# A change to a kernel

A Trainium2 kernel in Tile. Each change is traced through the code before it is run; then its result is given, and at the end why.

## The inputs

From the reference program:

~~~python
D_MODEL = 1024
BATCH = 1
SEQ = 256
DEPTH = 2
GRID_W = 64
CTX_LEN = 256
N_MIXERS = 2
CHUNK = 64
EPS = 1e-6
N_ADA = 6
M_HEADS = 4
M_DV = D_MODEL // M_HEADS
M_DK = M_DV // 2
M_CONV = 3
M_QK = M_HEADS * M_DK
M_V = M_HEADS * M_DV
M_PROJ = 2 * M_QK + 2 * M_V + 4 * M_HEADS
H_HEADS = 8
H_DK = 128
H_DV = D_MODEL // H_HEADS
H_K = H_HEADS * H_DK
H_V = H_HEADS * H_DV
H_PROJ = 3 * H_K + 2 * H_V
N_EXPERTS = 16
N_GROUPS = 4
E_PER_GROUP = N_EXPERTS // N_GROUPS
TOP_K = 2
D_EXPERT = 512
N_MLSTM = (DEPTH + 1) // 2
N_HGRN = DEPTH // 2
kernel_name = 'hybrid_mlstm_hgrn2_moe_dit'
_drawn_inputs = setup_inputs
def setup_inputs(seed: int = 0) -> dict:
    key = jax.random.key(seed)
    ks = iter(jax.random.split(key, 32))
    f32 = jnp.float32
    def w(shape, fan_in, scale=1.0):
        return (scale * fan_in ** -0.5) * jax.random.normal(next(ks), shape, f32)
    def gain(shape):
        return 1.0 + 0.05 * jax.random.normal(next(ks), shape, f32)
    def small(shape, s=0.02):
        return s * jax.random.normal(next(ks), shape, f32)
    forget_base = jnp.linspace(3.0, 6.0, M_HEADS, dtype=f32)
    zeros_h = jnp.zeros((M_HEADS,), f32)
    gate_base = jnp.concatenate([zeros_h, forget_base, zeros_h, forget_base])
    return {
        'x': jax.random.normal(next(ks), (BATCH, SEQ, D_MODEL), f32),
        'c': jax.random.normal(next(ks), (BATCH, D_MODEL), f32),
        'ctx': jax.random.normal(next(ks), (BATCH, CTX_LEN, D_MODEL), f32),
        'c_ctx': jax.random.normal(next(ks), (D_MODEL,), f32),
        'ada_w': w((DEPTH, D_MODEL, N_ADA * D_MODEL), D_MODEL, 0.5),
        'ada_b': small((DEPTH, N_ADA * D_MODEL)),
        'norm_mix_g': gain((DEPTH, D_MODEL)),
        'norm_ffn_g': gain((DEPTH, D_MODEL)),
        'final_g': gain((D_MODEL,)),
        'm_w_in': w((N_MLSTM, D_MODEL, M_PROJ), D_MODEL),
        'm_conv_w': w((N_MLSTM, M_CONV, 2 * M_QK), M_CONV),
        'm_conv_b': small((N_MLSTM, 2 * M_QK)),
        'm_gate_b': gate_base + small((N_MLSTM, 4 * M_HEADS), 0.1),
        'm_head_g': gain((N_MLSTM, M_V)),
        'm_w_out': w((N_MLSTM, M_V, D_MODEL), M_V),
        'h_w_in': w((N_HGRN, D_MODEL, H_PROJ), D_MODEL),
        'h_lower_bounds': small((DEPTH, 2 * H_K), 0.1),
        'h_head_g': gain((N_HGRN, H_V)),
        'h_w_out': w((N_HGRN, H_V, D_MODEL), H_V),
        'router_w': w((D_MODEL, N_EXPERTS), D_MODEL),
        'router_bias': small((N_EXPERTS,), 0.01),
        'e_w_gate': w((DEPTH, N_EXPERTS, D_MODEL, D_EXPERT), D_MODEL),
        'e_w_up': w((DEPTH, N_EXPERTS, D_MODEL, D_EXPERT), D_MODEL),
        'e_w_down': w((DEPTH, N_EXPERTS, D_EXPERT, D_MODEL), D_EXPERT),
    }
def setup_inputs(seed=0):
    import zlib
    import numpy as np
    out = dict(_drawn_inputs(seed))
    spreads = {}
    factors = {'m_conv_b': 8.0, 'm_head_g': 3.044, 'h_lower_bounds': 8.0, 'h_head_g': 2.81}
    for name, (base, spread) in spreads.items():
        noise = np.random.default_rng([zlib.crc32(name.encode()), seed]).standard_normal(out[name].shape)
        drawn = base * np.exp(spread * noise) if base else spread * noise
        out[name] = __import__('jax').numpy.asarray(drawn.astype(out[name].dtype))
    for name, factor in factors.items():
        out[name] = (out[name] * factor).astype(out[name].dtype)
    return out
~~~

## The kernel

This version passes the check below. Parts that the changes do not touch are left out, as marked.

~~~python
import math
from contextlib import ExitStack
import concourse.bass as bass
import concourse.tile as tile
from concourse import mybir
from concourse.masks import make_identity
import concourse._compat as _compat
def _warn_once_fixed(msg, *args, **kwargs):
    kwargs.pop("level", None)
_compat.warn_once_per_call_stack = _warn_once_fixed
_compat.log.warn_once_per_call_stack = _warn_once_fixed
FT = mybir.dt.float32
FR = mybir.dt.float32r
I32 = mybir.dt.int32
U32 = mybir.dt.uint32
AF = mybir.ActivationFunctionType
OP = mybir.AluOpType
AX = mybir.AxisListType
ET = mybir.EngineType
PSUM = bass.MemoryType.PSUM
DRAM = bass.MemoryType.DRAM
D = 1024
KT = 8
NE = 16
EPS = 1e-6
NW = 4
SLOTS = dict(p=NW, x=2, y=1, z=2)
def view(t, off, dims):
    return bass.AP(tensor=t.tensor, offset=t.offset + off, ap=[list(t.ap[0])] + dims)
class Net:
    def __init__(self, tc, st):
        self.tc, self.nc = tc, tc.nc
        nc = self.nc
        self.const = st.enter_context(tc.tile_pool(name="const", bufs=1))
        self.wp = st.enter_context(tc.tile_pool(name="wp", bufs=NW))
        self.res = st.enter_context(tc.tile_pool(name="res", bufs=1))
        self.wk = st.enter_context(tc.tile_pool(name="wk", bufs=2))
        self.ps = st.enter_context(tc.tile_pool(name="ps", bufs=2, space=PSUM))
        self.dr = st.enter_context(tc.tile_pool(name="dr", bufs=1, space=DRAM))
        self.wx = {}
        self.plan, self.loaded, self.free = [], 0, 0
        self.queue, self.limit, self.later = [], None, []
        self.units, self.ready, self.la = [], [], 1
    def constants(self):
        nc = self.nc
        self.ident = self.const.tile([128, 128], FT, name="ident")
        make_identity(nc, self.ident)
        self.ones = self.const.tile([128, 128], FT, name="ones")
        nc.gpsimd.memset(self.ones, 1.0)
        self.upper = self.const.tile([128, 128], FT, name="upper")
        nc.gpsimd.affine_select(out=self.upper, in_=self.ones, pattern=[[1, 128]], compare_op=OP.is_gt,
                                fill=0.0, base=0, channel_multiplier=-1)
    def psum(self, tag, shape=(128, 512)):
        return self.ps.tile(list(shape), FT, name=tag, tag=tag, bufs={"mm": 4, "s": 2, "bc": 2}[tag])
    def add(self, key, src, shape, pool="p"):
        self.plan.append((key, src, shape, pool))
    def pump(self):
        while self.loaded < (len(self.plan) if self.limit is None else self.limit):
            key, src, shape, pool = self.plan[self.loaded]
            if pool != "p" and pool not in self.wx:
                return
            if sum(1 for e in self.plan[self.free:self.loaded] if e[3] == pool) >= SLOTS[pool]:
                return
            t = self.slot(pool)
            v = t[:, 0:shape[0] * shape[1]].rearrange("p (k n) -> p k n", k=shape[0])
            now, self.later = src + self.later, []
# ... lines 67 to 73 stand in the diff
            self.queue.append((key, v))
            self.loaded += 1
    def slot(self, pool):
        return (self.wp if pool == "p" else self.wx[pool]).tile([128, 4096], FT, name="w", tag="w")
    def take(self, key):
        self.pump()
        i = [q[0] for q in self.queue].index(key)
        return self.queue.pop(i)[1]
    def done(self, n=1):
        self.free += n
        self.pump()
    def unit(self):
        if not self.ready:
            self.prep_unit()
        u = self.ready.pop(0)
        while self.units and len(self.ready) < self.la:
            key = self.units[0][0]
            if key is not None and key != self.cur[0] and all(q[0] != key for q in self.queue):
                break
            self.prep_unit()
        return u
    cur = (None, None)
    alt = turn = False
    def prep_unit(self, pool=False):
        key, fn, last = self.units.pop(0)
        if key is not None and key != self.cur[0]:
            self.cur = (key, self.take(key))
        self.turn = not self.turn
        self.ready.append(self.split(fn(self.cur[1]), pool or self.alt and self.turn))
        if last:
            self.done()
    def add_units(self, key, views):
        for i, fn in enumerate(views):
            self.units.append((key, fn, i == len(views) - 1))
    def split(self, w, pool=False):
        nc = self.nc
        n = w.free_size()
        sp = self.sp[0]
        self.sp = self.sp[1:] + [sp]
        hi = sp.tile([128, n], FR, name="whi", tag="whi")
        lo = sp.tile([128, n], FR, name="wlo", tag="wlo")
        sh = lambda t: t.rearrange("p (a b) -> p a b", b=w.shape[-1])
        nc.scalar.activation(sh(hi), w, AF.Copy)
        if pool:
            nc.gpsimd.tensor_tensor(sh(lo), w, sh(hi).bitcast(FT), op=OP.subtract)
        else:
            nc.vector.tensor_tensor(sh(lo), w, sh(hi).bitcast(FT), op=OP.subtract)
        return sh(hi), sh(lo)
    def warm(self, n):
        p = self.psum("mm")
        for _ in range(n):
            self.nc.tensor.matmul(p, self.ident, self.ones[:, None, :].to_broadcast([128, 4, 128]), start=True, stop=True)
    def mm3(self, out, l, r, start, stop):
        mm = self.nc.tensor.matmul
        mm(out, l[0], r[0], start=start, stop=False)
        mm(out, l[0], r[1], start=False, stop=False)
        mm(out, l[1], r[0], start=False, stop=stop)
    ROWS = dict(c=0, nm=2, nf=4, cw=6, cb=9, mg=10, hg=11, lb=12)
    def vector_loads(self, c, c_ctx, norm_mix_g, norm_ffn_g, conv_w, conv_b, m_head_g, h_head_g, lower):
        nc, r = self.nc, self.ROWS
        self.nt = self.hp.tile([128, 4, D], FT, name="nt", tag="H")
        self.cols = self.const.tile([128, KT, 16], FT, name="cols")
        self.cT = self.const.tile([128, KT, 32], FT, name="cT")
        nc.vector.memset(self.cT, 0.0)
        self.R = self.nt[0:4, 0], self.nt[0:12, 2]
        for a, src in (("c", c_ctx[None, :]), (1, c), ("nm", norm_mix_g), ("nf", norm_ffn_g), ("cw", conv_w),
                       ("cb", conv_b), ("mg", m_head_g), ("hg", h_head_g),
                       ("lb", lower.rearrange("l (t c) -> (l t) c", t=2))):
            o = r.get(a, a)
            if a == "nf":
                yield
            R, o, eng = (self.R[0], o, nc.sync) if o < 4 else (self.R[1], o - 4, nc.gpsimd)
            eng.dma_start(R[o:o + src.shape[0]], src)
    def vectors(self, i):
        nc, R = self.nc, self.R[i]
        n = (4, 12)[i]
        p = self.psum("bc", [128, KT, n])
        for k in range(KT):
            nc.tensor.transpose(p[:, k], R[:, k * 128:(k + 1) * 128], self.ident[:n, :n])
        if i == 0:
# ... lines 154 to 177 left out
    def ada0(self, norm):
        nc, ab = self.nc, self.ab0
        G = self.G1[0] = self.const.tile([128, 2, KT], FT, name="G01")
        for a in range(4):
            p = self.psum("mm", [128, 128])
# ... lines 183 to 191 left out
            p = self.psum("mm", [128, 128])
# ... lines 193 to 208 left out
    def ada(self, l, g, ahead=None):
# ... lines 210 to 220 left out
        for a in range(4):
            p = self.psum("mm")
# ... lines 223 to 230 left out
        p = self.psum("s")
# ... lines 232 to 270 left out
    def normT(self, l, S, cols=False, dg=None):
# ... lines 272 to 278 left out
        if early:
            dg = t[:, 3, 0:512].rearrange("p (a b) -> p a b", a=4)
            sq = t[:, 1].bitcast(mybir.dt.bfloat16)
            for i in range(2):
                ss = self.sumsq(S[2 * i:2 * i + 2], [sq[:, j * D:(j + 1) * D] for j in range(2)])
# ... lines 284 to 288 left out
        def first(i, k2, f):
            G, sh = self.G1[l], self.modc[l][:, 0]
            p = self.psum("bc")
            for b in range(2):
                for j in range(2):
                    nc.tensor.matmul(p[:, b * 256 + j * 128:b * 256 + (j + 1) * 128],
                                     S[2 * i + j][:, (k2 + b) * 128:(k2 + b + 1) * 128], dg[:, 2 * i + j],
# ... lines 296 to 312 left out
        last = None
        for c, g in enumerate(todo):
            new = (*g, fs[c % 4])
            first(*new)
            if last:
                second(*last)
            last = new
            if early and g[0] == 1 or g is todo[-1]:
                second(*last)
                last = None
            yield
    def tok_proj(self, xT, js, ps):
        js = list(js)
        ps += [self.psum("mm") for _ in range((len(js) + 1) // 2)]
# ... lines 327 to 366 left out
    def col_chunk(self, key, w, o):
        self.add(key, [(slice(0, 512), w.rearrange("(k p) n -> p k n", p=128)[:, :, o:o + 512])], (KT, 512))
    def gates(self, p):
# ... lines 370 to 373 left out
        F = F[0:36]
# ... lines 375 to 392 left out
        p = self.psum("s", [128, 512])
# ... lines 394 to 413 left out
    def m_proj(self, h, hT, out, ys=None):
        nc, mp = self.nc, self.mp
        if ys is None:
            ys = []
            for a in range(2):
                u = self.unit()
                p = self.psum("mm")
# ... lines 421 to 426 left out
        ps = []
        for _ in self.tok_proj(hT, range(4), ps):
# ... lines 429 to 445 left out
    def m_core(self, h, q, k, V, H):
        nc, mp = self.nc, self.mp
        nm, Wt, pos = [], [], ({}, {})
        for d in range(2):
            b = self.psum("bc", [128, 512])
# ... lines 451 to 457 left out
        for s in range(4):
            if s % 2 == 0:
                yield
            S = self.psum("s", [128, 512])
            nc.tensor.matmul(S, k[:, s * 128:(s + 1) * 128], q, start=True, stop=True)
            for d in range(2):
# ... lines 464 to 473 left out
                for r0, r1 in self.runs(ts):
                    x = W[:, at[r0]:at[r0] + r1 - r0]
                    nc.vector.tensor_tensor(x, x, S[:, r0 * 128:r1 * 128].rearrange("p (a b) -> p a b", b=128),
                                            op=OP.mult)
        for t in range(4):
            if t % 2 == 0:
                yield
            for d in range(2):
                p = self.psum("mm", [128, 512])
# ... lines 483 to 495 left out
    def gate(self, H, hT, js, heads, u):
# ... lines 497 to 499 left out
        ps = []
        for _ in self.tok_proj(hT, js, ps):
# ... lines 502 to 514 left out
    def gates_silu(self, H, hT):
# ... lines 516 to 519 left out
        for u in range(4):
            ps = []
            for _ in self.tok_proj(hT, (2, 3), ps):
# ... lines 523 to 536 left out
    def readout(self, H, nj, gcol, out, cols=False):
# ... lines 538 to 541 left out
        for k in range(KT):
            if k == KT // 2:
                yield
            p = self.psum("bc", [128, 512])
# ... lines 546 to 554 left out
    def out_proj(self, ro, yT, S, g, l, side):
        nc = self.nc
        nj = len(S)
        self.ssq = self.wk.tile([128, nj, 4], FT, name=f"ssq{nj}", bufs=1)
        lg = self.psum("s", [128, 128])
        nc.scalar.preload_act_table(AF.Sqrt)
        ST = None
        for u in range(4):
            x = slice(u * 256, (u + 1) * 256)
            ps = []
            for i, _ in enumerate(self.tok_proj(yT, range(nj), ps)):
                if u == 0:
                    next(ro, None)
                elif i == 0:
                    ST = self.router_T(S, u - 1)
            if u:
                self.router_M(l, side, ST, lg, u - 1)
            for j in range(nj):
                t = self.wk.tile([128, 512], FT, name="upd", tag="t3")[:, 0:256]
                nc.vector.tensor_tensor(t, ps[j // 2][:, (j % 2) * 256:(j % 2) * 256 + 256], g[j][:, x], op=OP.mult)
                nc.vector.tensor_tensor(S[j][:, x], S[j][:, x], t, op=OP.add)
                nc.gpsimd.tensor_tensor(self.hs[j][:, x], S[j][:, x], self.rows[4, side[j]][:, x], op=OP.mult)
            for j in range(nj):
                nc.scalar.activation(self.junk(256), S[j][:, x], AF.Square, accum_out=self.ssq[:, j, u:u + 1])
        self.router_M(l, side, self.router_T(S, 3), lg, 3)
        self.lgT = lg
    def router_T(self, S, u):
        nc = self.nc
        nj = len(S)
        ST = self.rt.tile([128, 2, nj * 128], FT, name="ST", bufs=2)
        for k in range(2):
            p = self.psum("bc")
            for j in range(nj):
                nc.tensor.transpose(p[:, j * 128:(j + 1) * 128], S[j][:, (2 * u + k) * 128:(2 * u + k + 1) * 128],
# ... lines 589 to 632 left out
    def h_proj(self, h, hT, out):
# ... lines 634 to 636 left out
        T = hq.tile([128, 3, 256], FT, name="T", bufs=2)
# ... lines 638 to 640 left out
        for a in range(3):
            u = self.unit()
            n0 = 0 if a else 256
            p = self.psum("mm")
# ... lines 645 to 663 left out
            P = f[:, 256:512]
            if d == 0:
                v.memset(P[:, 255:256], 1.0)
                v.tensor_tensor_scan(P[:, 254::-1], f[:, 255:0:-1], self.one255, 1.0, op0=OP.mult, op1=OP.mult)
            else:
                v.memset(P[:, 0:1], 1.0)
                v.tensor_tensor_scan(P[:, 1:256], f[:, 0:255], self.one255, 1.0, op0=OP.mult, op1=OP.mult)
            v.scalar_tensor_tensor(Kc[:, d], s[:, 0:256], om, P, op0=OP.mult, op1=OP.mult)
            v.tensor_tensor(X[:, 1 - d, 256:], q, T[:, d], op=OP.mult)
            yield
    def h_core(self, h, pr, I, O):
# ... lines 675 to 681 left out
        def prep(a):
            hh = 1 << a
            nb = 256 // hh
            T = tl[-1]
# ... lines 686 to 695 left out
        def score(k_, q_):
            p = self.psum("s", [128, 2, 128])
# ... lines 698 to 707 left out
        p = self.psum("bc")
# ... lines 709 to 718 left out
        p = self.psum("bc")
# ... lines 720 to 740 left out
        T = tl[-1]
# ... lines 742 to 748 left out
        p = self.psum("bc", [128, 2, 128])
# ... lines 750 to 755 left out
        for j in range(2):
            p = self.psum("bc", [128, 2, 128])[:, 0]
# ... lines 758 to 792 left out
    def router_consts(self, l):
# ... lines 794 to 797 left out
        p = self.psum("s", [128, 2, 32])
# ... lines 799 to 804 left out
    def route(self, l, S, side, rows):
        nc, wk, mo, v = self.nc, self.h2p, self.mo, self.nc.vector
        J = len(S)
        T = self.T = J * 128
# ... lines 809 to 818 left out
        p = self.psum("s", [128, 128])
# ... lines 820 to 836 left out
        self.warm(4 + J // 4)
        bc = lambda a: a[:, None, :].to_broadcast([128, J, NE])
        sel = wk.tile([128, J, NE], FT, name="sel", bufs=1)
        v.tensor_tensor(sel, s, bc(self.rb), op=OP.add)
        four = lambda t: t.rearrange("p j (g e) -> p j g e", g=4)
        def ranks(q, n, r):
            C = wk.tile([128, n, 4, 3], FT, name=f"rc{n}", bufs=1)
            for o, op in ((0, OP.is_gt), (2, OP.is_ge)):
                v.tensor_tensor(C[:, :, o:o + 2, 0:2], q[:, :, None, 2 - o:4 - o].to_broadcast([128, n, 2, 2]),
                                q[:, :, o:o + 2, None].to_broadcast([128, n, 2, 2]), op=op)
            q2 = q.rearrange("p n (a b) -> p n a b", b=2)
            C2 = C.rearrange("p n (a b) c -> p n a b c", b=2)
            for o, op in ((0, OP.is_gt), (1, OP.is_ge)):
                v.tensor_tensor(C2[:, :, :, o, 2], q2[:, :, :, 1 - o], q2[:, :, :, o], op=op)
            v.tensor_reduce(r, C, axis=AX.X, op=OP.add)
# ... lines 852 to 865 left out
        p = self.psum("s", [128, 128])
# ... lines 867 to 880 left out
        self.warm(2)
# ... lines 882 to 889 left out
        P = self.pickP(0, 0)
        if J > 3:
            modulated(3)
        x0 = self.pickM(0, 0, P)
# ... lines 894 to 905 left out
        p2 = self.psum("s", [128, 3, 128])
# ... lines 907 to 939 left out
        if self.chip:
# ... lines 941 to 948 left out
        if not self.chip:
# ... lines 950 to 964 left out
    NP, AHEAD, MORE = 3, 3, 2
    def moe_tiles(self, late=False):
        nc = self.nc
        if late:
            one = lambda shape, name: [self.ml.tile(shape, FT, name=f"{name}{i}") for i in range(1 if self.chip else 2)] * 2
            self.xTb, self.sgb = one([128, 4, 128], "xTb"), one([64, 512], "sgb")
            if self.chip:
                v = [self.spare[:, i, h * 512:(h + 1) * 512] for i in range(2) for h in range(2)]
                self.yp = v[:2], v[2:]
                self.yt = [v] + [[self.ml.tile([128, 512], FT, name=f"y{i}")] for i in "bc"]
# ... lines 975 to 981 left out
        tiles = lambda name, n: [self.mo.tile([128, 512], FT, name=f"{name}{i}", bufs=1) for i in range(n)]
        if self.chip:
# ... lines 984 to 990 left out
    def fill(self):
# ... lines 992 to 994 left out
        if self.chip:
# ... lines 996 to 1011 left out
    def scatter(self, e, b):
# ... lines 1013 to 1019 left out
        for x in self.scat:
            self.tc.declare_no_dep(i.ins, x.ins, reason="rows of other tokens or choices")
        self.scat.append(i)
    def pickP(self, e, b):
# ... lines 1024 to 1028 left out
        E = self.yt[0][0] if b else self.wk.tile([128, 512], FT, name="pe", tag="ab")
        E = E[:, 0:J * 128].rearrange("p (k s) -> p k s", s=64)
        v.tensor_tensor(E, self.iotaS[:, None, 0:64].to_broadcast([128, 2 * J, 64]),
                        t.rearrange("p k j -> p (k j)")[:, :, None].to_broadcast([128, 2 * J, 64]), op=OP.is_equal)
        P = E[:, 0:J]
        v.tensor_tensor(P, P, E[:, J:], op=OP.add)
        return P
    def pickM(self, e, b, P):
        p = self.psum("s" if b else "bc")
        J = self.T // 128
        for j in range(J):
            for h in range(2):
                self.nc.tensor.matmul(p[64 * h:64 * h + 64], P[:, j], self.hs[j][:, h * 512:(h + 1) * 512], start=j == 0,
# ... lines 1042 to 1045 left out
    def xpose(self, x, b, xT=None):
        nc = self.nc
        p = self.psum("s" if b else "bc")
# ... lines 1049 to 1058 left out
    def gate_up(self, W, xT, arm=0, few=False, mid=None, a=None):
        nc = self.nc
        p = self.psum("s" if arm else "mm")
# ... lines 1062 to 1074 left out
    def downT(self, a, arm=0):
        nc = self.nc
        pt = self.psum("s" if arm else "bc")
# ... lines 1078 to 1082 left out
        else:
            aT = self.aT0 if self.chip else self.wk.tile([128, 512], FT, name="aT", tag="t2")
        aT = aT[:, 0:64 * n].rearrange("p (a b) -> p a b", a=n)
        nc.scalar.activation(aT, pt[:, 0:64 * n].rearrange("p (a b) -> p a b", a=n), AF.Copy)
        return aT
    def downM(self, W, aT, arm=False):
        p = self.psum("s" if arm else "mm")
        few = aT.shape[1] == 2
        g = 32 if few else 64
        n = 8 * g
        for f in range(4):
            x = aT[:, f % 2, f // 2 * 32:f // 2 * 32 + 32] if few else aT[:, f]
            for i in range(128 // g):
                self.nc.tensor.matmul(p[g * i:g * i + g, 0:n], x, W[2][:, f, i * n:(i + 1) * n],
                                      start=f == 0, stop=f == 3)
        return p
    def weigh(self, p, e, b, y=None, few=False):
        v = self.nc.vector
        c = e * 8 + b
        pair = self.chip and b == 0
        swap = pair and e % 2
        y = self.ytile(e, b) if y is None else y
        if few:
            part = [(slice(64 * h, 64 * h + 32), slice(256 * q, 256 * q + 256),
                     slice(64 * h + 32 * q, 64 * h + 32 * q + 32)) for h in range(2) for q in range(2)]
        else:
            part = [(r, slice(0, 512), r) for r in ((slice(0, 64), slice(64, 128)) if pair else (slice(0, 128),))]
        z = self.wk.tile([128, 512], FT, name="ze", tag="t3") if 0 in self.g2 else None
        for r, x, o in part:
            q = p[o, 0:x.stop - x.start]
            if pair:
                h = r.start // 64
                a = 64 * (h ^ swap)
                to = self.yp[e // 2 % 2][h][a:a + r.stop - r.start, x]
            else:
                to = y[r, x]
            v.scalar_tensor_tensor(to, q, self.sw[r, 1, c:c + 1], self.g2[1][r, x], op0=OP.mult, op1=OP.mult)
            if 0 in self.g2:
                v.scalar_tensor_tensor(z[r, x], q, self.sw[r, 0, c:c + 1], self.g2[0][r, x], op0=OP.mult, op1=OP.mult)
        if 0 in self.g2:
            for h in range(0, 128, 64) if few else (0,):
                r = slice(h, h + 32) if few else slice(0, 128)
                v.tensor_tensor(y[r], y[r], z[r], op=OP.add)
    def arms(self, f, n, engines):
        nc = self.nc
        eng = dict(g=(ET.Pool, nc.gpsimd), p=(ET.PE, nc.tensor), a=(ET.Activation, nc.scalar), v=(ET.DVE, nc.vector))
        return self.tc.Switch({eng[x][0]: eng[x][1].value_load(f, min_val=0, max_val=n - 1) for x in engines}, n)
    def moves(self, move, e, engines="g"):
        for arm in self.arms(self.lv[:, e:e + 1], 3, engines):
            for b in range(1, 1 + arm):
                move(e, b)
    def choice(self, e, b):
        c = e * 8 + b
        if self.chip:
            P = self.cb[min(b, 2) - 1]
        else:
            P = self.xtile(e + 1, b)[:, 0:self.T] if b < self.NP else self.xg[1][2][:, 0:self.T]
        self.nc.vector.tensor_scalar(P, self.it2, self.tk[:, c:c + 1], None, op0=OP.is_equal)
        return P
    def choices(self, i):
        P = self.wk.tile([128, 512], FT, name="c", tag="ab") if i == NE // 2 - 1 else self.ml.tile(
            [128, 512], FT, name="c")
        Ps = [P[:, h * self.T:(h + 1) * self.T] for h in range(2)]
        for h in range(2):
            self.nc.vector.tensor_scalar(Ps[h], self.it2, self.tkp[:, h, i:i + 1], None, op0=OP.is_equal)
        return Ps
    def combine(self, e, b, y=None, P=None, before=None, after=None):
        nc = self.nc
        two = type(P) is list
        if not two:
            y = self.ytile(e, b) if y is None else y
            P = self.choice(e, b) if P is None else P
        for j, s in enumerate(self.S):
            if before:
                before(j)
            for h in range(2):
                p = self.psum("s" if b else "mm")
                t = slice(j * 128, (j + 1) * 128)
                if two:
                    nc.tensor.matmul(p, P[h][:, t], self.yp[e // 2 % 2][h], start=True, stop=True)
                else:
                    o = slice(64 * h, 64 * h + 64)
                    nc.tensor.matmul(p, P[o, t], y[o], start=True, stop=True)
                x = s[:, h * 512:(h + 1) * 512]
# ... lines 1167 to 1172 stand in the diff
        for arm in self.arms(self.fl[:, b, e:e + 1], 2, "gpav"):
            if arm == 1:
                if W is None:
                    W = []
                    for i, w in enumerate(self.ew):
                        n = w.shape[2]
                        t = self.slot(("x", "x", "z" if self.chip else "y")[i]).rearrange("p (k n) -> p k n", n=n)
                        self.nc.gpsimd.dma_start(t, w[e].rearrange("(k p) f -> p k f", p=128))
                        W.append(t)
                x, y = self.xg[2][0], self.yt[2][0]
                if self.chip:
                    x = self.pickM(e, b, self.pickP(e, b))
                else:
                    self.gather(e, b, x)
                a = self.gate_up(W, self.xpose(x, 1), 1)
                self.weigh(self.downM(W, self.downT(a, 1), True), e, b, y)
                self.combine(e, b, y)
                self.more(W, e, b + 1)
    def blocks(self, W, e, b, a, more):
        if not more:
            self.finish(W, e, b, self.downT(a, b))
            return
        xT = self.xT(b + 1)
        self.xpose(self.xtile(e, b + 1), b + 1, xT)
        t = self.downT(a, b)
        for kind in self.arms(self.kind[:, b + 1, e:e + 1], 3, "pav"):
            a2 = self.gate_up(W, xT, b + 1, kind == 0)
            self.finish(W, e, b, t)
            if kind == 0:
                self.finish(W, e, b + 1, self.downT(a2, b + 1), True)
            else:
                self.blocks(W, e, b + 1, a2, kind == 2 and b + 2 < self.NP)
            if self.chip and (kind < 2 or b + 2 == self.NP):
                self.warm(2 if b == 0 else 1)
                for i in range(1, b + 2):
                    self.combine(e, i, P=self.cb[i - 1])
    def finish(self, W, e, b, t, few=False):
        self.weigh(self.downM(W, t, b > 0), e, b, few=few)
        if self.chip and b:
            self.choice(e, b)
    def fetch(self, e):
        if e + self.AHEAD < NE and not self.chip:
            self.gather(e + self.AHEAD, 0)
        if e + self.MORE < NE:
            self.moves(self.gather, e + self.MORE)
    def experts(self, l, route):
        nc, chip = self.nc, self.chip
        nxt = self.x0
        for e in range(NE):
            xT, last = nxt, e == NE - 1
            W = [self.take(("e", l, e, i)) for i in range(3)]
            P = C = None
            if chip:
                if not last:
# ... lines 1227 to 1236 stand in the diff
                self.tokens(self.xg[0][1].bitcast(I32)[:, 0:self.T])
            if e:
                self.fetch(e)
            nxt = None if last else self.xT(0)
            sg = self.hidden()
            def run(few, more=False):
                a = self.gate_up(W, xT, few=few, mid=None if e else route, a=sg)
                if e == 0:
                    next(route, None)
                    yield
# ... lines 1247 to 1253 stand in the diff
                    self.finish(W, e, 0, self.downT(a), True)
                elif e == 0:
                    for arm in self.arms(self.fl[:, 1, 0:1], 2, "pav"):
                        self.blocks(W, 0, 0, a, arm)
                else:
                    self.blocks(W, e, 0, a, more)
            if e == 0:
                yield from run(False)
                self.fetch(e)
            else:
                for kind in self.arms(self.kind[:, 0, e:e + 1], 3, "pav"):
                    for _ in run(kind == 0, kind == 2):
                        pass
            if not last:
                if not chip:
                    self.scatter(e, 0)
                    self.moves(self.scatter, e)
                self.done(3)
                if C:
                    self.combine(e - 3, 0, P=C)
    def moe_chunks(self, l, wg, wu, wd):
        r = lambda w: w.rearrange("(k p) f -> p k f", p=128)
        for i in range(3 * NE):
            e, m = divmod(i, 3)
            w = (wg, wu, wd)[m][l, e]
            n = w.shape[1]
            self.add(("e", l, e, m), [(slice(0, n), r(w))], (4096 // n, n), ("ppppxxy", "ppppxxzz")[l][i % (7 + l)])
        if l in self.F:
            T = self.F[l].shape[0] // 2
            for c in range(T // 256):
                self.add(("F", l, c), [(slice((2 * j + k) * D, (2 * j + k + 1) * D),
                                        self.F[l][k * T + (2 * c + j) * 128:k * T + (2 * c + j + 1) * 128][:, None, :])
                                       for j in range(2) for k in range(2)], (1, 4096))
    def zero_rows(self, l):
        z = self.wk.tile([128, 512], FT, name="z", tag="t3")
        self.nc.gpsimd.memset(z, 0.0)
        o = self.F[l].rearrange("(p r) (h c) -> p (r h) c", p=128, c=512)
        self.nc.scalar.dma_start(o, z[:, None, :].to_broadcast(list(o.shape)))
    def moe_layer(self, l, S, side, pools, ew):
        nc = self.nc
        J = len(S)
        chip = self.chip = l not in self.F
        self.T = J * 128
        self.ew = [w[l] for w in ew]
        with ExitStack() as ph:
            self.mo = ph.enter_context(self.pool(f"mo{l}", 2))
            self.wx["x"] = ph.enter_context(self.pool(f"wx{l}", SLOTS["x"]))
            if chip:
                self.wx["z"] = ph.enter_context(self.pool(f"wz{l}", SLOTS["z"]))
            self.l, self.S = l, S
            with self.pool(f"h2{l}", 1, "right") as self.h2p:
                rows, self.g2 = {}, {}
                for i in sorted(set(side)):
                    rows[3, i] = self.row(l, i, 3, self.h2p.tile([128, D], FT, name=f"r3{i}"), nc.sync)
                    t = self.g2[i] = self.mo.tile([128, 512], FT, name=f"g2{i}", bufs=1)
                    for h in range(2):
                        nc.sync.dma_start(t[64 * h:64 * h + 64], self.MD[l][i, 5 * D + h * 512:5 * D + (h + 1) * 512]
                                          .partition_broadcast(64))
                if not chip:
                    self.limit = next(i for i, e in enumerate(self.plan) if e[0] == ("F", l, 0))
                self.pump()
                self.moe_tiles()
                route = self.route(l, S, side, rows)
                next(route)
                self.fill()
                experts = self.experts(l, route)
                next(experts)
            if not chip:
                pools.close()
            self.ml = ph.enter_context(self.pool(f"ml{l}", 1))
            if not chip:
                self.wx["y"] = ph.enter_context(self.pool(f"wy{l}", SLOTS["y"], "right"))
            self.moe_tiles(late=True)
            for _ in experts:
                pass
            self.done(3)
            fs = None
# ... lines 1331 to 1337 stand in the diff
                        self.moves(self.combine, NE - 1, "pv")
                    for arm in self.arms(self.anym, 2, "gpav"):
                        if arm == 1:
                            for e in range(NE):
                                self.more(None, e, self.NP)
            if chip:
# ... lines 1344 to 1351 stand in the diff
                return
            self.warm(3)
            rs = []
            dg = self.wk.tile([128, J, 128], FT, name="dg", tag="t3")
            def after(j):
                if j > 1:
                    i = 2 * len(rs)
                    r = self.rstd(S[i:i + 2], D, [self.xg[1][1].bitcast(mybir.dt.bfloat16)] * 2)
                    for k in range(2):
                        nc.vector.tensor_scalar(dg[:, i + k], self.ident, r[:, k:k + 1], None, op0=OP.mult)
                    rs.append(r)
            def before(j):
                for k in range(2):
                    eng = nc.gpsimd if (j, k) in ((1, 0), (3, 0), (1, 1)) else nc.vector
                    eng.tensor_tensor(S[j], S[j], fs[j][:, k], op=OP.add)
            self.combine(NE - 1, 0, P=P, before=before, after=after)
            self.done(J // 2)
            self.wx = {}
            return dg
def weave(main, others):
    for _ in main:
        for o in list(others):
            if next(o, others) is others:
                others.remove(o)
def body(tc, x, c, ctx, c_ctx, ada_w, ada_b, norm_mix_g, norm_ffn_g, final_g, m_w_in, m_conv_w, m_conv_b, m_gate_b,
         m_head_g, m_w_out, h_w_in, h_lower_bounds, h_head_g, h_w_out, router_w, router_bias, e_w_gate, e_w_up,
         e_w_down, out):
    nc = tc.nc
    with ExitStack() as st:
        n = Net(tc, st)
        st.enter_context(tc.manual_schedule())
        pool = n.pool = lambda name, bufs, side="left": tc.tile_pool(name=name, bufs=bufs, side=side, reuse_waits="tile")
        n.F = {0: n.dr.tile([1024, D], FT, name="F0")}
        ada = [(0, 1), (0, 2), (1, 0), (1, 1), (1, 2)]
        for a in range(4):
            n.ada0_chunk(a, ada_w)
            if a == 1:
                n.m_chunk(m_w_in[0], 0)
        for h in range(5):
            for a in range(4):
                if h < 4 and a == (1, 2, 2, 2)[h]:
                    if h < 3:
                        n.m_chunk(m_w_in[0], h + 1)
                    else:
                        n.col_chunk(("mo", 0), m_w_in[0], 2048)
                n.ada_chunk(*ada[h], a, ada_w)
        n.col_chunk(("mo", 1), m_w_in[0], 2560)
        for h in range(2):
            n.col_chunk(("mw", h), m_w_out[0], h * 512)
        n.moe_chunks(0, e_w_gate, e_w_up, e_w_down)
        for h in range(2):
            n.col_chunk(("hi", h), h_w_in[0], 3072 + h * 512)
        for h in range(8):
            n.h_chunk(h_w_in[0], h)
        for h in range(2):
            n.col_chunk(("hg", h), h_w_in[0], 4096 + h * 512)
        for h in range(2):
            n.col_chunk(("hw", h), h_w_out[0], h * 512)
        n.moe_chunks(1, e_w_gate, e_w_up, e_w_down)
        SS = [n.res.tile([128, 2, D], FT, name=f"S{i}") for i in range(2)]
        S = [SS[j // 2][:, j % 2] for j in range(4)]
        rr = ExitStack()
        with ExitStack() as ph:
            n.sp = [ph.enter_context(pool("sp", 3))]
            n.la = 2
            n.hp = ph.enter_context(pool("hp", 1))
            mp = ExitStack()
            n.mp = mp.enter_context(pool("mp", 1))
            n.constants()
            vl = n.vector_loads(c, c_ctx, norm_mix_g, norm_ffn_g, m_conv_w[0], m_conv_b, m_head_g, h_head_g,
                                h_lower_bounds)
            load = lambda j: nc.sync.dma_start(S[j], (ctx, x)[j // 2][0, (j % 2) * 128:(j % 2 + 1) * 128])
            for l in range(2):
                n.ada_init(l, ada_b, norm_ffn_g)
            n.G1, n.bias = {}, []
            n.ada0_bias()
            load(0)
            load(1)
            next(vl)
            n.limit = 1
# ... lines 1432 to 1437 left out
            for _ in vl:
# ... lines 1439 to 1449 left out
            n.warm(3)
            nt = n.normT(0, S)
# ... lines 1452 to 1454 left out
            us, ps = [], [n.psum("s"), n.psum("s"), n.psum("mm")]
# ... lines 1456 to 1459 left out
            for a in range(4):
                next(a0)
                if a == 1:
                    us += [n.unit() for _ in range(3)]
# ... lines 1464 to 1470 left out
                if a == 0:
                    n.warm(1)
                next(nt)
                if a == 0:
                    n.warm(1)
                next(nt)
                if a == 0:
                    n.warm(2)
# ... lines 1479 to 1483 left out
            for _ in range(2):
# ... lines 1485 to 1490 left out
            for h in range(4):
# ... lines 1492 to 1497 left out
                for cr in tail + cores:
                    for _ in cr:
# ... lines 1500 to 1504 left out
            for u in range(4):
                g = n.gate(H, hT, range(4), 4, u)
                for _ in range(2):
# ... lines 1508 to 1510 left out
                if u == 1:
                    for cr in tail + cores:
                        for _ in cr:
# ... lines 1514 to 1520 left out
                for _ in g:
# ... lines 1522 to 1532 left out
            n.out_proj(ro, yT, S, [g1[j // 2] for j in range(4)], 0, (0, 0, 1, 1))
            rt.close()
        n.limit = next(i for i, e in enumerate(n.plan) if e[0][0] == "F")
        dg = n.moe_layer(0, S, (0, 0, 1, 1), rr, (e_w_gate, e_w_up, e_w_down))
        rr = ExitStack()
        with ExitStack() as ph:
# ... lines 1539 to 1551 left out
            for i, _ in enumerate(n.normT(1, S, True, dg=dg)):
# ... lines 1553 to 1555 left out
            I = n.hp.tile([128, 4, D], FT, name="I", tag="H")
            H = SS[0]
            for u in range(4):
                ps = []
                for _ in n.tok_proj(hT, range(4), ps):
# ... lines 1561 to 1572 left out
            for _ in range(9):
# ... lines 1574 to 1583 left out
            for _ in gs:
# ... lines 1585 to 1594 left out
            n.out_proj(ro, yT, S[2:], [g1, g1], 1, (1, 1))
# ... lines 1596 to 1598 left out
        def last(j=None):
            s = S[2:]
            if j is None:
                fin["g"] = [n.xg[k][0] for k in (0, 2)]
                for h, f in enumerate(fin["g"]):
                    nc.sync.dma_start(f, final_g[h * 512:(h + 1) * 512].partition_broadcast(128))
                fin["ss"] = n.wk.tile([128, 2], FT, name="ss2")
                return
            x = [slice(h * 512, (h + 1) * 512) for h in range(2)]
            z = n.yp[0], n.xg[1]
            if j < 2:
                nc.scalar.activation(n.xg[0][1].bitcast(mybir.dt.bfloat16), s[j], AF.Square,
                                     accum_out=fin["ss"][:, j:j + 1])
                for h in range(2):
                    (nc.gpsimd, nc.vector)[j].tensor_tensor(z[j][h], s[j][:, x[h]], fin["g"][h], op=OP.mult)
                return
            r = n.rsqrt(fin["ss"], 1.0 / D, 2)
            for h in range(2):
                nc.scalar.activation(z[0][h], z[0][h], AF.Copy, scale=r[:, 0:1])
                nc.vector.tensor_scalar(z[1][h], z[1][h], r[:, 1:2], None, op0=OP.mult)
                for j in (1, 0):
                    nc.sync.dma_start(out[j * 128:(j + 1) * 128, x[h]], z[j][h])
        n.spare = SS[0]
        n.last = last
        n.moe_layer(1, S[2:], (1, 1), rr, (e_w_gate, e_w_up, e_w_down))
# ... lines 1624 to 1641 left out
~~~

## The check

Each version is built for the chip and then run in the instruction-level simulator with its race detector on. The run must end, and the outputs must be finite and agree with the reference within bounds. A version can fail by a data race, a semaphore race, a deadlock, NaN or inf, wrong values, a read of memory that it has not written, or a refusal by the build. The simulator fills memory that was never written with NaN and refuses most reads of bytes that still belong to an earlier tile. Tile gives a tile its slot at its first write; tiles of one tag take their slots in the order in which the code first writes them, while other ready work may be reordered; a deadlock over slots is found when the kernel is built.

## Change 1, to the kernel above

~~~diff
--- before.py
+++ after.py
@@ -67,7 +67,7 @@
             if key == ("m", 0):
                 now, self.later = now[:2], now[2:]
             for o, sl, ap in [(v, *x) if len(x) == 2 else x for x in now]:
-                for k in range(0, 8, 4) if key[0] == "e" and key[2] == NE - 1 and key[3] < 2 else (None,):
+                for k in range(0, 8, 4) if key[0] == "e" and key[2] > NE - 3 and key[3] < 2 else (None,):
                     ks = slice(None) if k is None else slice(k, k + 4)
                     self.nc.sync.dma_start(o[:, ks, sl], ap[:, ks])
             self.later = [(v, *x) for x in self.later]
@@ -1167,6 +1167,10 @@
                 nc.vector.tensor_tensor(x, x, p, op=OP.add)
             if after:
                 after(j)
+    def pairs(self, j, i):
+        for h in range(2):
+            self.nc.tensor.matmul(self.acc[2 * j + h], self.C[i][h][:, j * 128:(j + 1) * 128], self.yp[i][h],
+                                  start=i == 0, stop=i == 1)
     def more(self, W, e, b):
         if b >= self.T // 64:
             return
@@ -1227,10 +1231,11 @@
                     P = self.pickP(e + 1, 0)
                 if e in (3, 5, 7, 9):
                     C = self.choices((e - 3) // 2)
-                if e in (10, 12, 14):
+                if e in (10, 12):
                     self.combine(e - 2, 0, P=self.choices(e // 2 - 1))
                 if last:
-                    self.C = self.choices(e // 2)
+                    self.C = [self.choices(i) for i in (e // 2 - 1, e // 2)]
+                    self.acc = [self.psum("mm") for _ in range(2)]
             elif last:
                 self.warm(3)
                 self.limit = None
@@ -1247,7 +1252,7 @@
                 if not last:
                     x = self.pickM(e + 1, 0, P) if P is not None else self.xtile(e + 1, 0)
                 elif chip:
-                    self.warm(1)
+                    self.pairs(0, 0)
                 if not last:
                     self.xpose(x, 0, nxt)
                 if few:
@@ -1331,7 +1336,7 @@
             if not chip:
                 fs = [self.take(("F", l, c))[:, 0].rearrange("p (j k d) -> p j k d", j=2, k=2) for c in range(J // 2)]
                 fs = [f[:, j] for f in fs for j in range(2)]
-            P = self.C if chip else self.choice(NE - 1, 0)
+            P = None if chip else self.choice(NE - 1, 0)
             for arm in self.arms(self.anym if chip else self.late, 2, "gpav"):
                 if arm == 1:
                     if not chip:
@@ -1344,8 +1349,14 @@
                 self.last()
             nc.scalar.preload_act_table(AF.Sqrt)
             if chip:
-                self.warm(1)
-                self.combine(NE - 1, 0, P=P, after=self.last)
+                self.acc += [self.psum(x) for x in ("mm", "bc")]
+                self.pairs(1, 0)
+                for j in range(2):
+                    self.pairs(j, 1)
+                    for h in range(2):
+                        x = S[j][:, h * 512:(h + 1) * 512]
+                        nc.vector.tensor_tensor(x, x, self.acc[2 * j + h], op=OP.add)
+                    self.last(j)
                 self.last(J)
                 pools.close()
                 self.wx = {}
~~~

### Trace

1. The diff, hunk by hunk.
   - `pump`: the split of an expert's gate and up loads into two DMAs now covers `key[2] > NE - 3`, so experts 14 and 15, in both layers.
   - New method `pairs(j, i)`: two matmuls into `self.acc[2*j+h]`, reading `self.C[i][h]` and `self.yp[i][h]`, with `start=i == 0`, `stop=i == 1`.
   - `experts`: the combine at e=14 goes. At e=15 `self.C` becomes two choice pairs, and `self.acc` two "mm" PSUM tiles.
   - `run`: `self.warm(1)` becomes `self.pairs(0, 0)` for the last expert on chip.
   - `moe_layer`: `P` is None on chip. The tail takes one more "mm" and one "bc" tile, runs the remaining pairs, adds to `S` and calls `self.last(j)`.

2. Split loads. For gate and up, `n = w.shape[1]` = 512, so the tile is viewed as (8, 512). `range(0, 8, 4)` gives k=0 and 4, and `ks` covers 0..3 and 4..7: all 4096 columns, each once. `key[3] < 2` excludes the down weights, whose view has only four k rows. Both DMAs write disjoint parts of one tile, and each reader depends on the DMA whose part it reads. Closed.

3. Are the right experts paired? The pair index is e // 2.
   - At e=3, 5, 7, 9, `choices((e-3)//2)` gives pairs 0, 1, 2, 3.
   - At e=10, `choices(4)` with `combine(8)`; at e=12, `choices(5)` with `combine(10)`.
   - At e=15, `e // 2 - 1` = 6 and `e // 2` = 7.

   Pair 6 (experts 12 and 13) was written by `weigh` to `yp[6 % 2]` = `yp[0]`; pair 7 to `yp[1]`. So `self.C[0]` matches `yp[0]` and `self.C[1]` matches `yp[1]`. Every pair 0..7 is added exactly once.

4. Can the choice tiles overwrite each other? `choices(6)` takes name "c" in `ml`, one buffer. Its earlier holder, pair 5, is last read by the combine at e=12, which precedes it. `choices(7)` meets `i == NE // 2 - 1` and uses `wk` tag "ab". `pickP` with b=0 is not called for the last expert, and `wk` has a second buffer for the "ab" tile of `hidden`. Both tiles stay live to the end.

5. PSUM slots. The tags have 4, 2 and 2 buffers, 8 banks in all, and each [128, 512] fp32 tile is 2 KiB, one bank. At e=15:
   - `gate_up` arm 0 takes "mm", then `acc[0]` and `acc[1]` take two at their first write in `pairs(0, 0)`, then `downM` takes "mm". That is four.
   - `gate_up`'s tile is read by the activation path and released. `warm` in `blocks` then uses one of the two slots left.
   - The b>0 paths use "s" in `gate_up`, `downM` and `combine`, so the held banks do not starve them.
   - In the tail `acc[2]` is the third held "mm" and `acc[3]` one "bc".

   No instruction that would free an `acc` bank waits for a further "mm" slot, so no cycle forms.

6. `pairs(0, 0)` is traced within each of three Switch arms, since `run` is called for each `kind`. Does every path write `acc[0]` and `acc[1]`? The `elif chip` sits before the `few` test, so all arms do, each with `start=True`. At run time one arm executes, and later `pairs(0, 1)` adds with `start=False`. The Trainium skill's PSUM page says a `first_mm` clears bits only in its own bank and quadrants; each `acc` tile has its own bank, so no other group's start clears these bits. A tile first written in an arm and read outside resembles `y` in layer 0, which `finish` writes in arms and `scatter` reads afterwards, though any earlier fill of it is left out.

7. Operands. `C[i][h][:, j*128:(j+1)*128]` is [128, 128], since T = 256 and j is 0 or 1; `yp[i][h]` is [128, 512]. The output is [128, 512]. Both operands are SBUF fp32. The add takes one SBUF and one PSUM input on the Vector engine, which meets the skill's limit of one PSUM tensor input. Legal.

8. Does anything overwrite `yp[0]` before `pairs(1, 0)`? Pair 6 now remains there after e=15.
   - `last(0)` writes `z[0]`, which is `n.yp[0]`. `pairs(1, 0)` stands before the j loop, so all reads of `yp[0]` precede that write in code and Tile orders the overwrite. `last()` with j None writes only `xg[0][0]`, `xg[2][0]` and allocates `ss2`.
   - Experts 14 and 15 write `yp[1]`.
   - `pickP` with b nonzero writes `self.yt[0][0]`. On chip `self.yt = [v] + ...` and `self.yp = v[:2], v[2:]`, so as printed that is `yp[0][0]`.

9. Following that last item: `more(None, e, self.NP)` runs under `anym` after the experts and before `pairs(1, 0)`. If its inner arm ran, `pickP` would replace half of pair 6 and tokens 128..255 would be wrong. It was harmless earlier because pair 6 was combined at e=14. The inner arm needs an expert with more than 3 × 64 = 192 of 256 tokens. There are 512 picks over 16 experts, 32 on average, and the router weights are random with a bias of scale 0.01, so such a load is improbable. Built but not executed, the accesses remain ordered by Tile. For b=1 and 2 the body of `xtile` is left out; had it used this buffer at run time, expert 13 would already have destroyed expert 12's rows in the passing version.

10. Remaining tail. `last(j)` follows both adds to `S[j]`, as the old `after` hook did. `last(J)` is still called with 2. Conditional combines add to the same `S` earlier; addition order changes rounding only. The removed `warm` calls write scratch PSUM nobody reads.

11. Weighing: no certain fault was met. The one real weakness is the reuse of `yp[0][0]` by `more`, which needs an expert with over 192 tokens and would give wrong values. The riskiest new access otherwise is `last(0)` writing `yp[0]`, closed by `self.pairs(1, 0)` standing before the loop. The slots count out. The forecast is that it passes, with the rare `more` arm and the first write in an arm as residual doubts.

Verdict before the run: it passes the check (chance of passing: 77 in 100).

### Result

The version deadlocked.

~~~text
DeadlockException: Deadlock detected!
Tile mm_37189 (needed by I-37153, BassTileSwitchBlock from kernel.py::1202) is waiting for a slot of tag 'mm' (without tag= or offset=, a tile's tag is its name) of pool 'ps' (bufs=4); only 2 of that tag's slots are held (by mm_36962, mm_36963), but this control-flow block can't start until as many are free as its body uses.
If the tiles on a line above must be live at the same time, raise bufs= for their tag or give some of them another tag.
  line 1649, in kernel: with tile.TileContext(nc) as tc:
~~~

## Trying a fix

The switch at line 1202 is the one in `blocks`. Before it, `self.pairs(0, 0)` in `run` has written both `self.acc` tiles, the likely holders mm_36962 and mm_36963, which stay live until the tail. Two of four "mm" slots remain. The body of the switch traces `downM` for block 0, a `warm` in the nested `blocks`, and the outer `warm`: three "mm" tiles along arm 2, more over all arms. The block wants those slots free together before it starts, and their holders are released only after it. A repair must hold no accumulator across this switch. Starting the sums after the experts does that. Placed before the `anym` switch, both pair-6 reads also precede the overwrite of `yp[0][0]` that step 9 found.

~~~diff
--- before.py
+++ after.py
@@ -1236,5 +1236,4 @@
                 if last:
                     self.C = [self.choices(i) for i in (e // 2 - 1, e // 2)]
-                    self.acc = [self.psum("mm") for _ in range(2)]
             elif last:
                 self.warm(3)
@@ -1253,5 +1252,5 @@
                     x = self.pickM(e + 1, 0, P) if P is not None else self.xtile(e + 1, 0)
                 elif chip:
-                    self.pairs(0, 0)
+                    self.warm(1)
                 if not last:
                     self.xpose(x, 0, nxt)
@@ -1338,4 +1337,8 @@
                 fs = [f[:, j] for f in fs for j in range(2)]
             P = None if chip else self.choice(NE - 1, 0)
+            if chip:
+                self.acc = [self.psum(x) for x in ("mm", "mm", "mm", "bc")]
+                for j in range(2):
+                    self.pairs(j, 0)
             for arm in self.arms(self.anym if chip else self.late, 2, "gpav"):
                 if arm == 1:
@@ -1350,6 +1353,4 @@
             nc.scalar.preload_act_table(AF.Sqrt)
             if chip:
-                self.acc += [self.psum(x) for x in ("mm", "bc")]
-                self.pairs(1, 0)
                 for j in range(2):
                     self.pairs(j, 1)
~~~

The `blocks` switch again meets no held accumulator. Three "mm" banks and one "bc" bank are now held across the `anym` switch, but its chip arm reaches `pickM`, `xpose`, `gate_up`, `downT`, `downM` and `combine` with nonzero block numbers, so each takes "s". The tail asks for no further printed PSUM tile. The longer-lived choice tile of pair 6 in `ml` has no later request. Left-out lines are the remaining doubt, a modest one. Chance of passing: 86 in 100.

The patched version passed the check.

The run confirms that the build passes once no accumulator spans the switch in `blocks`; the patched version was not run on a chip. The patch cures the fault, giving up `pairs(0, 0)` inside the last expert. "three "mm" tiles along arm 2" is false: the outer `warm` needs `kind < 2 or b + 2 == self.NP`, so a path makes two requests. "A repair must hold no accumulator across this switch" goes further than the message, which reports two held slots: no run tried holding one. No run tested the move ahead of `anym` alone.

## Why change 1 failed

The deciding rule comes from the message: this control-flow block can't start until as many "mm" slots are free as its body uses. That charge falls on the traced body, not on one path.

For b=0 each of the three arms takes one "mm" through `downM`. Arms 0 and 1 each add the outer `warm`, and arm 2 adds one `warm` in each of the three arms of its nested block. That is eight requests, at most two per path. Two free slots did not suffice, and the version before the change passed with `bufs=4`, so the charge is three or four slots. It is not the sum of eight requests, since the tag has only four slots. How it is reckoned is not printed.

Before the change no "mm" tile written ahead of this block had a reader after it: `warm` in `run` leaves a tile that nobody reads, and the result of `gate_up` goes into `downT` before the block. The lines of `gate_up` that read its PSUM tile are left out. Holding tiles across a switch is not itself the fault: the patched version holds three "mm" tiles and one "bc" tile across the `anym` switch, whose printed chip body asks only for "s".

On a chip. The build stops while the instructions are being ordered, so no program exists and nothing reaches a chip.

The trace in hindsight. Step 5 went wrong: "That is four" and "No instruction that would free an `acc` bank waits for a further "mm" slot, so no cycle forms." It counted slots tile by tile, as in straight code, and assumed `warm` could simply use "one of the two slots left". Its conclusion that "the held banks do not starve" the b>0 paths is false too: the switch that holds those paths also takes "mm", through `downM` for block 0 and through `warm`, and it could not start. Step 6 noticed the three arms and asked whether each wrote `acc`, but not how many slots they take. Step 11 repeated the error with "The slots count out."

Step 9 overstates its second fault in one point. `pickP` fills 256 columns of `yp[0][0]`, the tile for the first model half, which is a quarter of pair 6 and not half. At risk were model columns 0 to 255 of those tokens 128 to 255 that are routed to experts 12 and 13. The patched version reads pair 6 for both j before the `anym` switch, so this overwrite now comes after its reads. No run is shown to have reached that arm.

To carry over. When a change keeps PSUM tiles live across a Tile Switch, compare the slots of the tag that the whole block body uses, nested arms included, with the slots left free at entry. Requests along one path can be too low a count, and the sum over all arms can be too high, as here, where it exceeds the tag's four slots; where the count is in doubt, the build decides.
